# When each token block's mLSTM and GLA preparation is issued in the pipelined chunk loop of the mix phase

A Trainium2 kernel in Tile, reviewed for correctness before it was run.

## The reference

~~~python
import jax
import jax.numpy as jnp
from jax import lax
import numpy as np
D_MODEL = 1024
BATCH = 1
SEQ = 1024
DEPTH = 1
DEC_BATCH = 8
DEC_SEQ = 8
PAST_LEN = 8192
PAGE_SIZE = 128
N_META = 16
CONV_W = 4
CHUNK = 64
LRU_W = 256
LRU_BLOCKS = 4
LRU_BD = LRU_W // LRU_BLOCKS
LRU_C = 8.0
ML_H = 4
ML_D = 96
ML_W = ML_H * ML_D
GLA_H = 4
GLA_DK = 48
GLA_DV = 96
GLA_KW = GLA_H * GLA_DK
GLA_VW = GLA_H * GLA_DV
GLA_RANK = 16
GLA_TAU = 16.0
MIX_W = LRU_W + ML_W + GLA_VW
IN_SIZES = (LRU_W, LRU_W, ML_W, ML_W, GLA_KW, GLA_KW, GLA_VW, GLA_VW, GLA_RANK)
D_IN = 2 * LRU_W + 2 * ML_W + 2 * GLA_KW + 2 * GLA_VW + GLA_RANK
D_FF = 2816
EPS = 1e-6
kernel_name = 'hymba_style_rglru_mlstm_gla_macaron_step'
def _split_points():
    pts, acc = [], 0
    for s in IN_SIZES[:-1]:
        acc += s
        pts.append(acc)
    return pts
def rmsnorm(x, g):
    x32 = x.astype(jnp.float32)
    y = x32 * lax.rsqrt(jnp.mean(x32 * x32, axis=-1, keepdims=True) + EPS)
    return (y * g.astype(jnp.float32)).astype(x.dtype)
def head_rmsnorm(h, g):
    Bsz, L, H, Dh = h.shape
    y = h * lax.rsqrt(jnp.mean(h * h, axis=-1, keepdims=True) + EPS)
    return y.reshape(Bsz, L, H * Dh) * g.astype(jnp.float32)
def swiglu(x, w1, w3, w2):
    return (jax.nn.silu(x @ w1) * (x @ w3)) @ w2
def causal_conv(u, buf, w, b):
    L = u.shape[1]
    ext = jnp.concatenate([buf.astype(u.dtype), u], axis=1)
    out = ext[:, 0:L] * w[0]
    for j in range(1, CONV_W):
        out = out + ext[:, j:j + L] * w[j]
    return out + b, ext[:, ext.shape[1] - (CONV_W - 1):]
def rglru(x, h0, wa, ba, wx, bx, lam):
    Bsz, L, _ = x.shape
    xb = x.reshape(Bsz, L, LRU_BLOCKS, LRU_BD)
    r = jax.nn.sigmoid(jnp.einsum('blni,nij->blnj', xb, wa).reshape(Bsz, L, LRU_W) + ba)
    ig = jax.nn.sigmoid(jnp.einsum('blni,nij->blnj', xb, wx).reshape(Bsz, L, LRU_W) + bx)
    log_a = -LRU_C * r * jax.nn.softplus(-lam)
    a = jnp.exp(log_a)
    bterm = jnp.sqrt(-jnp.expm1(2.0 * log_a)) * (ig * x)
    bterm = bterm.at[:, 0].add(a[:, 0] * h0)
    def combine(left, right):
        a1, b1 = left
        a2, b2 = right
        return a1 * a2, a2 * b1 + b2
    _, hs = lax.associative_scan(combine, (a, bterm), axis=1)
    return hs, hs[:, -1]
def mlstm_chunk(state, inp):
    C = state[0].astype(jnp.float32)
    n = state[1].astype(jnp.float32)
    m = state[2].astype(jnp.float32)
    q, k, v, li, lf = inp
    T = q.shape[1]
    causal = jnp.tril(jnp.ones((T, T), dtype=bool))
    qs = q * (ML_D ** -0.5)
    b = jnp.cumsum(lf, axis=1).transpose(0, 2, 1)
    lih = li.transpose(0, 2, 1)
    dmat = jnp.where(causal, b[..., :, None] - b[..., None, :] + lih[..., None, :], -jnp.inf)
    m_inter = b + m[..., None]
    m_t = jnp.maximum(m_inter, jnp.max(dmat, axis=-1))
    w_intra = jnp.exp(dmat - m_t[..., None])
    w_inter = jnp.exp(m_inter - m_t)
    s = jnp.einsum('bthd,bshd->bhts', qs, k) * w_intra
    num = (jnp.einsum('bhts,bshe->bthe', s, v)
           + jnp.einsum('bthd,bhde->bthe', qs, C) * w_inter.transpose(0, 2, 1)[..., None])
    den = jnp.sum(s, axis=-1) + w_inter * jnp.einsum('bthd,bhd->bht', qs, n)
    denom = jnp.maximum(jnp.abs(den), jnp.exp(-m_t)).transpose(0, 2, 1)[..., None]
    h = num / denom
    m_new = m_t[..., -1]
    wk = jnp.exp(b[..., -1:] - b + lih - m_new[..., None])
    decay = jnp.exp(b[..., -1] + m - m_new)
    C_new = decay[..., None, None] * C + jnp.einsum('bhs,bshd,bshe->bhde', wk, k, v)
    n_new = decay[..., None] * n + jnp.einsum('bhs,bshd->bhd', wk, k)
    return (C_new, n_new, m_new), h
def gla_chunk(S, inp):
    S = S.astype(jnp.float32)
    q, k, v, lg = inp
    T = q.shape[1]
    causal = jnp.tril(jnp.ones((T, T), dtype=bool))
    bc = jnp.cumsum(lg, axis=1)
    diff = jnp.where(causal[None, :, :, None, None], bc[:, :, None] - bc[:, None, :], -jnp.inf)
    A = jnp.einsum('bthk,bshk,btshk->bhts', q, k, jnp.exp(diff))
    o = jnp.einsum('bhts,bshv->bthv', A, v) + jnp.einsum('bthk,bhkv->bthv', q * jnp.exp(bc), S)
    last = bc[:, -1]
    S_new = jnp.exp(last)[..., None] * S + jnp.einsum('bshk,bshv->bhkv', k * jnp.exp(last[:, None] - bc), v)
    return S_new, o
def run_chunked(chunk_fn, state, inputs, prompt):
    if not prompt:
        return chunk_fn(state, inputs)
    state, out_meta = chunk_fn(state, tuple(a[:, :N_META] for a in inputs))
    rest = tuple(a[:, N_META:] for a in inputs)
    Bsz, L = rest[0].shape[0], rest[0].shape[1]
    nc = L // CHUNK
    chunks = tuple(a.reshape((Bsz, nc, CHUNK) + a.shape[2:]).swapaxes(0, 1) for a in rest)
    state, outs = lax.scan(chunk_fn, state, chunks)
    out_rest = outs.swapaxes(0, 1).reshape((Bsz, L) + outs.shape[3:])
    return state, jnp.concatenate([out_meta, out_rest], axis=1)
def mix(h, st, lp, prompt):
    f32 = jnp.float32
    lru_h, lru_conv, m_C, m_n, m_m, m_conv, g_S = st
    Bsz, L, _ = h.shape
    z = h @ lp['w_in']
    u_r, g_r, u_m, z_m, q_g, k_g, v_g, g_g, a_lr = jnp.split(z, _split_points(), axis=-1)
    xr, lru_conv_new = causal_conv(u_r, lru_conv, lp['lru_conv_w'], lp['lru_conv_b'])
    hr, lru_h_new = rglru(xr.astype(f32), lru_h.astype(f32), lp['lru_wa'], lp['lru_ba'],
                          lp['lru_wx'], lp['lru_bx'], lp['lru_lambda'].astype(f32))
    y_r = jax.nn.gelu(g_r.astype(f32)) * hr
    cm, m_conv_new = causal_conv(u_m, m_conv, lp['ml_conv_w'], lp['ml_conv_b'])
    cm = jax.nn.silu(cm.astype(f32))
    cmh = cm.reshape(Bsz, L, ML_H, ML_D)
    umh = u_m.astype(f32).reshape(Bsz, L, ML_H, ML_D)
    mq = jnp.einsum('blhd,hde->blhe', cmh, lp['ml_wq'])
    mk = jnp.einsum('blhd,hde->blhe', cmh, lp['ml_wk'])
    mv = jnp.einsum('blhd,hde->blhe', umh, lp['ml_wv'])
    gin = jnp.concatenate([mq.reshape(Bsz, L, ML_W), mk.reshape(Bsz, L, ML_W), mv.reshape(Bsz, L, ML_W)], axis=-1)
    gates = gin @ lp['ml_w_if'] + lp['ml_b_if']
    li = gates[..., :ML_H]
    lf = jax.nn.log_sigmoid(gates[..., ML_H:])
    (m_C_new, m_n_new, m_m_new), hm = run_chunked(
        mlstm_chunk, (m_C.astype(f32), m_n.astype(f32), m_m.astype(f32)), (mq, mk, mv, li, lf), prompt)
    y_m = jax.nn.sigmoid(z_m.astype(f32)) * (head_rmsnorm(hm, lp['ml_norm_g']) + lp['ml_skip'] * cm)
    gq = q_g.astype(f32).reshape(Bsz, L, GLA_H, GLA_DK) * (GLA_DK ** -0.5)
    gk = k_g.astype(f32).reshape(Bsz, L, GLA_H, GLA_DK)
    gv = v_g.astype(f32).reshape(Bsz, L, GLA_H, GLA_DV)
    lg = (jax.nn.log_sigmoid(a_lr.astype(f32) @ lp['gla_w_up'] + lp['gla_b_up']) / GLA_TAU).reshape(Bsz, L, GLA_H, GLA_DK)
    g_S_new, og = run_chunked(gla_chunk, g_S.astype(f32), (gq, gk, gv, lg), prompt)
    y_g = head_rmsnorm(og, lp['gla_norm_g']) * jax.nn.silu(g_g.astype(f32))
    y = jnp.concatenate([y_r, y_m, y_g], axis=-1).astype(h.dtype) @ lp['w_out']
    return y, (lru_h_new, lru_conv_new, m_C_new, m_n_new, m_m_new, m_conv_new, g_S_new)
def trunk(x, states, lps, prompt):
    new_states = []
    for l in range(DEPTH):
        lp = lps[l]
        x = x + 0.5 * swiglu(rmsnorm(x, lp['ffn1_norm_g']), lp['ffn1_w1'], lp['ffn1_w3'], lp['ffn1_w2'])
        y, st = mix(rmsnorm(x, lp['mix_norm_g']), states[l], lp, prompt)
        x = x + y
        x = x + 0.5 * swiglu(rmsnorm(x, lp['ffn2_norm_g']), lp['ffn2_w1'], lp['ffn2_w3'], lp['ffn2_w2'])
        new_states.append(st)
    stacked = [jnp.stack([s[i] for s in new_states]) for i in range(7)]
    return x, stacked
def setup_inputs(seed: int = 0) -> dict:
    key = jax.random.key(seed)
    ks = iter(jax.random.split(key, 64))
    f32 = jnp.float32
    def nrm(shape, scale):
        return jax.random.normal(next(ks), shape, f32) * scale
    def gain(shape):
        return 1.0 + nrm(shape, 0.02)
    u = jax.random.uniform(next(ks), (DEPTH, LRU_W), f32, minval=0.9, maxval=0.999)
    s = u ** (1.0 / LRU_C)
    lru_lambda = jnp.log(s) - jnp.log1p(-s)
    ml_b_if = jnp.concatenate([nrm((DEPTH, ML_H), 0.1),
                               jax.random.uniform(next(ks), (DEPTH, ML_H), f32, minval=3.0, maxval=6.0)], axis=-1)
    return {
        'x_prompt': nrm((BATCH, SEQ, D_MODEL), 1.0),
        'x_sample': nrm((DEC_BATCH, DEC_SEQ, D_MODEL), 1.0),
        'state_lru_h': nrm((DEPTH, DEC_BATCH, LRU_W), 0.5),
        'state_lru_conv': nrm((DEPTH, DEC_BATCH, CONV_W - 1, LRU_W), 1.0),
        'state_mlstm_C': nrm((DEPTH, DEC_BATCH, ML_H, ML_D, ML_D), 1.0),
        'state_mlstm_n': jnp.abs(nrm((DEPTH, DEC_BATCH, ML_H, ML_D), 1.0)),
        'state_mlstm_m': nrm((DEPTH, DEC_BATCH, ML_H), 1.0),
        'state_mlstm_conv': nrm((DEPTH, DEC_BATCH, CONV_W - 1, ML_W), 1.0),
        'state_gla_S': nrm((DEPTH, DEC_BATCH, GLA_H, GLA_DK, GLA_DV), 0.3),
        'meta_tokens': nrm((N_META, D_MODEL), 1.0),
        'ffn1_norm_g': gain((DEPTH, D_MODEL)),
        'ffn1_w1': nrm((DEPTH, D_MODEL, D_FF), D_MODEL ** -0.5),
        'ffn1_w3': nrm((DEPTH, D_MODEL, D_FF), D_MODEL ** -0.5),
        'ffn1_w2': nrm((DEPTH, D_FF, D_MODEL), D_FF ** -0.5),
        'mix_norm_g': gain((DEPTH, D_MODEL)),
        'w_in': nrm((DEPTH, D_MODEL, D_IN), D_MODEL ** -0.5),
        'lru_conv_w': nrm((DEPTH, CONV_W, LRU_W), CONV_W ** -0.5),
        'lru_conv_b': nrm((DEPTH, LRU_W), 0.02),
        'lru_wa': nrm((DEPTH, LRU_BLOCKS, LRU_BD, LRU_BD), LRU_BD ** -0.5),
        'lru_ba': nrm((DEPTH, LRU_W), 0.02),
        'lru_wx': nrm((DEPTH, LRU_BLOCKS, LRU_BD, LRU_BD), LRU_BD ** -0.5),
        'lru_bx': nrm((DEPTH, LRU_W), 0.02),
        'lru_lambda': lru_lambda,
        'ml_conv_w': nrm((DEPTH, CONV_W, ML_W), CONV_W ** -0.5),
        'ml_conv_b': nrm((DEPTH, ML_W), 0.02),
        'ml_wq': nrm((DEPTH, ML_H, ML_D, ML_D), ML_D ** -0.5),
        'ml_wk': nrm((DEPTH, ML_H, ML_D, ML_D), ML_D ** -0.5),
        'ml_wv': nrm((DEPTH, ML_H, ML_D, ML_D), ML_D ** -0.5),
        'ml_w_if': nrm((DEPTH, 3 * ML_W, 2 * ML_H), (3 * ML_W) ** -0.5),
        'ml_b_if': ml_b_if,
        'ml_norm_g': gain((DEPTH, ML_W)),
        'ml_skip': gain((DEPTH, ML_W)),
        'gla_w_up': nrm((DEPTH, GLA_RANK, GLA_KW), GLA_RANK ** -0.5),
        'gla_b_up': nrm((DEPTH, GLA_KW), 0.1),
        'gla_norm_g': gain((DEPTH, GLA_VW)),
        'w_out': nrm((DEPTH, MIX_W, D_MODEL), MIX_W ** -0.5),
        'ffn2_norm_g': gain((DEPTH, D_MODEL)),
        'ffn2_w1': nrm((DEPTH, D_MODEL, D_FF), D_MODEL ** -0.5),
        'ffn2_w3': nrm((DEPTH, D_MODEL, D_FF), D_MODEL ** -0.5),
        'ffn2_w2': nrm((DEPTH, D_FF, D_MODEL), D_FF ** -0.5),
        'final_norm_g': gain((D_MODEL,)),
    }
def reference(x_prompt, x_sample, state_lru_h, state_lru_conv, state_mlstm_C, state_mlstm_n,
              state_mlstm_m, state_mlstm_conv, state_gla_S, meta_tokens,
              ffn1_norm_g, ffn1_w1, ffn1_w3, ffn1_w2, mix_norm_g, w_in,
              lru_conv_w, lru_conv_b, lru_wa, lru_ba, lru_wx, lru_bx, lru_lambda,
              ml_conv_w, ml_conv_b, ml_wq, ml_wk, ml_wv, ml_w_if, ml_b_if, ml_norm_g, ml_skip,
              gla_w_up, gla_b_up, gla_norm_g, w_out,
              ffn2_norm_g, ffn2_w1, ffn2_w3, ffn2_w2, final_norm_g):
    f32 = jnp.float32
    lps = [dict(ffn1_norm_g=ffn1_norm_g[l], ffn1_w1=ffn1_w1[l], ffn1_w3=ffn1_w3[l], ffn1_w2=ffn1_w2[l],
                mix_norm_g=mix_norm_g[l], w_in=w_in[l],
                lru_conv_w=lru_conv_w[l], lru_conv_b=lru_conv_b[l], lru_wa=lru_wa[l], lru_ba=lru_ba[l],
                lru_wx=lru_wx[l], lru_bx=lru_bx[l], lru_lambda=lru_lambda[l],
                ml_conv_w=ml_conv_w[l], ml_conv_b=ml_conv_b[l], ml_wq=ml_wq[l], ml_wk=ml_wk[l],
                ml_wv=ml_wv[l], ml_w_if=ml_w_if[l], ml_b_if=ml_b_if[l], ml_norm_g=ml_norm_g[l],
                ml_skip=ml_skip[l], gla_w_up=gla_w_up[l], gla_b_up=gla_b_up[l], gla_norm_g=gla_norm_g[l],
                w_out=w_out[l], ffn2_norm_g=ffn2_norm_g[l], ffn2_w1=ffn2_w1[l], ffn2_w3=ffn2_w3[l],
                ffn2_w2=ffn2_w2[l]) for l in range(DEPTH)]
    Bp = x_prompt.shape[0]
    meta = jnp.broadcast_to(meta_tokens.astype(x_prompt.dtype)[None], (Bp, N_META, D_MODEL))
    xp = jnp.concatenate([meta, x_prompt], axis=1)
    zero_state = (jnp.zeros((Bp, LRU_W), f32), jnp.zeros((Bp, CONV_W - 1, LRU_W), f32),
                  jnp.zeros((Bp, ML_H, ML_D, ML_D), f32), jnp.zeros((Bp, ML_H, ML_D), f32),
                  jnp.zeros((Bp, ML_H), f32), jnp.zeros((Bp, CONV_W - 1, ML_W), f32),
                  jnp.zeros((Bp, GLA_H, GLA_DK, GLA_DV), f32))
    xp, p_new = trunk(xp, [zero_state for _ in range(DEPTH)], lps, True)
    y_prompt = rmsnorm(xp, final_norm_g)[:, N_META:]
    s_states = [(state_lru_h[l], state_lru_conv[l], state_mlstm_C[l], state_mlstm_n[l],
                 state_mlstm_m[l], state_mlstm_conv[l], state_gla_S[l]) for l in range(DEPTH)]
    xs, s_new = trunk(x_sample, s_states, lps, False)
    y_sample = rmsnorm(xs, final_norm_g)
    return (y_prompt, y_sample,
            p_new[0], p_new[1], p_new[2], p_new[3], p_new[4], p_new[5], p_new[6],
            s_new[0], s_new[1], s_new[2], s_new[3], s_new[4], s_new[5], s_new[6])
_first_inputs = setup_inputs
def setup_inputs(seed=0):
    import zlib
    import numpy as np
    out = dict(_first_inputs(seed))
    spreads = {}
    factors = {'ffn1_norm_g': 4.761,
     'lru_ba': 8.0,
     'lru_bx': 8.0,
     'ml_norm_g': 8.0,
     'ml_skip': 8.0,
     'gla_norm_g': 8.0,
     'ffn2_norm_g': 7.791,
     'final_norm_g': 2.892}
    for name, (base, spread) in spreads.items():
        noise = np.random.default_rng([zlib.crc32(name.encode()), seed]).standard_normal(out[name].shape)
        drawn = base * np.exp(spread * noise) if base else spread * noise
        out[name] = jnp.asarray(drawn.astype(out[name].dtype))
    for name, factor in factors.items():
        out[name] = (out[name] * factor).astype(out[name].dtype)
    return out
_narrow_inputs = setup_inputs
def setup_inputs(seed=0):
    out = dict(_narrow_inputs(seed))
    wider = {'ml_norm_g': 7.69, 'ml_skip': 11.8, 'gla_norm_g': 7.12, 'final_norm_g': 3.26}
    for name, times in wider.items():
        mean = out[name].mean()
        out[name] = (mean + times * (out[name] - mean)).astype(out[name].dtype)
    return out
_drawn_inputs = setup_inputs
def setup_inputs(seed=0):
    import zlib
    import numpy as np
    out = dict(_drawn_inputs(seed))
    spreads = {}
    factors = {}
    for name, (base, spread) in spreads.items():
        noise = np.random.default_rng([zlib.crc32(name.encode()), seed]).standard_normal(out[name].shape)
        drawn = base * np.exp(spread * noise) if base else spread * noise
        out[name] = jnp.asarray(drawn.astype(out[name].dtype))
    for name, factor in factors.items():
        out[name] = (out[name] * factor).astype(out[name].dtype)
    return out
~~~

## The kernel before

This version deadlocked:

~~~text
DeadlockException: Deadlock detected!
Tile kT_10507 (needed by I-10516, InstTensorCopy from kernel.py::556) is waiting for a slot of tag 'kT' (without tag= or offset=, a tile's tag is its name) of pool 'mt' (bufs=3); all of that tag's slots are held by kT_10469, kT_10488, kT_9757.
Tile stg_13093 (needed by I-13094, InstDMACopy from kernel.py::1028) is waiting for a slot of tag 'stg' (without tag= or offset=, a tile's tag is its name) of pool 'mt' (bufs=3); all of that tag's slots are held by stg_13000, stg_13029, stg_13064.
Tile v1_10508 (needed by I-10525, InstMemset from kernel.py::559) is waiting for a slot of tag 'v1' (without tag= or offset=, a tile's tag is its name) of pool 'mt' (bufs=3); all of that tag's slots are held by v1_10470, v1_10489, v1_9758.
Tile pli_10531 (needed by I-10533, InstMatmult from kernel.py::570) is waiting for a slot of tag 'm' of pool 'p2m' (bufs=2); all of that tag's slots are held by pk_10511, pk_10517.
Tile cs24_11483 (needed by I-11484, InstTensorCopy from kernel.py::457) is waiting for a slot of tag 'cs24' (without tag= or offset=, a tile's tag is its name) of pool 'mt' (bufs=2); all of that tag's slots are held by cs24_11455, cs24_11469.
Tile z_11404 (needed by I-11405, InstDMACopy from kernel.py::745) is waiting for a slot of tag 'z' (without tag= or offset=, a tile's tag is its name) of pool 'mt' (bufs=1); all of that tag's slots are held by z_11115.
[cut]
~~~

Parts that the change does not touch are left out, as marked.

~~~python
from contextlib import ExitStack
import concourse.bass as bass
import concourse.tile as tile
from concourse import mybir
from concourse._compat import with_exitstack
F32 = mybir.dt.float32
F32R = mybir.dt.float32r
BF16 = mybir.dt.bfloat16
I32 = mybir.dt.int32
AF = mybir.ActivationFunctionType
OP = mybir.AluOpType
AX = mybir.AxisListType
PSUM = bass.MemoryType.PSUM
D = 1024
FF = 2816
NFB = FF // 128
T = 1104
EPS = 1e-6
NB = [336, 384, 384]
OFF = [0, 336, 720]
CHUNKS = [[(0, 80), (80, 128), (208, 128)], [(0, 128), (128, 128), (256, 128)], [(0, 128), (128, 128), (256, 128)]]
NSEG = 8
GELU_C = 0.7978845608028654
BOOST = 2500
@with_exitstack
def tile_step(ctx, tc, A, O):
    nc = tc.nc
    V, S, G, PE = nc.vector, nc.scalar, nc.gpsimd, nc.tensor
    cst = ctx.enter_context(tc.tile_pool(name="cst", bufs=1))
    big = ctx.enter_context(tc.tile_pool(name="big", bufs=1))
    wp = ctx.enter_context(tc.tile_pool(name="wp", bufs=3))
    psum = {}
    def psum_phase(ph, name, na, ny):
        psum["a"] = ph.enter_context(tc.tile_pool(name=name + "a", bufs=na, space=PSUM, reuse_waits="tile"))
        if ny:
            psum["y"] = ph.enter_context(tc.tile_pool(name=name + "y", bufs=ny, space=PSUM, reuse_waits="tile"))
    def pa(name):
        return psum["a"].tile([128, 512], F32, tag="a", name=name)
    def py(name):
        return psum["y"].tile([128, 512], F32, tag="y", name=name)
    def C(shape, name, dt=F32):
        return cst.tile(shape, dt, tag=name, name=name)
# ... lines 43 to 79 left out
    def slot(kind, b):
        return big.tile([128, 8, NB[b]], F32R, tag=f"{kind}{b}", name=f"{kind}{b}")
# ... lines 82 to 84 left out
    def rsq(tp, v, p, n, tag=""):
        y = tp.tile([128, 4], F32, tag="rsy" + tag, name="rsy")[:p, :n]
        a = tp.tile([128, 4], F32, tag="rsa" + tag, name="rsa")[:p, :n]
# ... lines 88 to 102 left out
    def square(tp, X, b, k):
        n = NB[b]
        if k == 0:
            sums[b] = tp.tile([128, 384], F32, tag="acc", name="acc", bufs=2)[:, :n]
            S.activation(sums[b], X[:, 0, :n], AF.Square)
        else:
            s = tp.tile([128, 384], F32, tag="sq", name="sq")[:, :n]
            S.activation(s, X[:, k, :n], AF.Square)
            V.tensor_tensor(sums[b], sums[b], s, OP.add)
    def rstd(tp, b, ss=None):
        v = tp.tile([128, 4], F32, tag="rsv", name="rsv")
# ... lines 114 to 125 left out
    def rstd_bc(tp, b, ss=None):
# ... lines 127 to 129 left out
        for j, (o, m) in enumerate(CHUNKS[b]):
            d = tp.tile([128, 128], F32, tag="dg", name="dg")
            V.tensor_scalar(d[:m, :m], ident[:m, :m], y[:m, j : j + 1], None, OP.mult)
            PE.matmul(q[:, o : o + m], ones[:m, :], d[:m, :m], start=True, stop=True)
        rb[b] = big.tile([128, n], F32, tag=f"rb{b}", name=f"rb{b}")
        S.copy(rb[b], q[:, :n])
    rb = {}
    def wload(*parts):
        raw = wp.tile([128, 8, 128], F32, tag="raw", name="wraw")
# ... lines 139 to 143 left out
        hi = wp.tile([128, 8, 128], F32R, tag="whi", name="whi")
        lo = wp.tile([128, 8, 128], F32R, tag="wlo", name="wlo")
# ... lines 146 to 153 left out
    def ffn(tp, X, w1, w3, w2, done):
        GRP = 2
        w1r = w1.rearrange("(k p) f -> p k f", p=128)
        w3r = w3.rearrange("(k p) f -> p k f", p=128)
        for f0 in range(0, NFB, GRP):
            hs = {}
            for f in range(f0, f0 + GRP):
                u1 = wload((0, 128, w1r[:, :, f * 128 : f * 128 + 128]))
                u3 = wload((0, 128, w3r[:, :, f * 128 : f * 128 + 128]))
                for b in range(3):
# ... lines 164 to 167 left out
                    t1 = tp.tile([128, 384], F32, tag="w0", name="t1")[:, :n]
                    t3 = tp.tile([128, 384], F32, tag="w1", name="t3")[:, :n]
                    h = tp.tile([128, 384], F32, tag="w2", name="h")[:, :n]
# ... lines 171 to 175 left out
                    hh = tp.tile([128, 384], F32R, tag=f"hh{f - f0}{b}", name="hh", bufs=1)
                    hl = tp.tile([128, 384], F32R, tag=f"hl{f - f0}{b}", name="hl", bufs=1)
# ... lines 178 to 197 left out
    def w_out(bs, out):
        ys = {}
        for b in bs:
            n = NB[b]
            ys[b] = (slot("sh", b), slot("sl", b))
            for k in range(8):
                t = wp.tile([128, 8, 128], F32, tag="raw", name="yraw").rearrange("p k c -> p (k c)")[:, :n]
# ... lines 205 to 213 left out
    PIECES = {
# ... lines 215 to 221 left out
    def mix(ph):
        psum_phase(ph, "p2", 2, 0)
        pools = {
            k: ph.enter_context(tc.tile_pool(name="p2" + k, bufs=n, space=PSUM, reuse_waits="tile"))
            for k, n in (("m", 2), ("n", 1), ("g", 2), ("h", 1))
        }
        def bank(k):
            return lambda name: pools[k].tile([128, 512], F32, tag=k, name=name)
        pm, pn2, pg1, pg2 = (bank(k) for k in "mngh")
        mc = ph.enter_context(tc.tile_pool(name="mc", bufs=1, reuse_waits="tile"))
        mt = ph.enter_context(tc.tile_pool(name="mt", bufs=2, reuse_waits="tile"))
        def K(shape, name, dt=F32):
            return mc.tile(shape, dt, tag=name, name=name)
        def U(shape, tag, bufs=None, dt=F32):
            return mt.tile(shape, dt, tag=tag, name=tag, bufs=bufs)
# ... lines 237 to 392 left out
        def unit(nm, i):
# ... lines 394 to 401 left out
            for b in range(3):
# ... lines 403 to 405 left out
                st = U([128, 384], "stg", 3)[:, :n]
                if nm == "qk" and i < 2:
                    V.scalar_tensor_tensor(st, p[:, :n], 48**-0.5, rb[b], OP.mult, OP.mult)
                else:
# ... lines 410 to 462 left out
        def lru(b):
# ... lines 464 to 506 left out
            if b != 1:
                k, src = (8, hs8) if b == 0 else (1, hcar[:, :, None])
                for c in range(2):
# ... lines 510 to 513 left out
                    nc.scalar.dma_start(O["p_h" if b else "s_h"][:, 128 * c : 128 * c + 128], t[:k])
        def mprep(b):
            n = NB[b]
            um = U([128, 3, 388], "um", 1)
# ... lines 518 to 591 left out
            for j, (o, m) in enumerate(CHUNKS[b]):
# ... lines 593 to 600 left out
                else:
                    if j == 0:
                        mp = mcar
                    else:
                        c = 15 if (b == 0 and j == 1) else o - 1
                        mp = mm[:, c : c + 1]
                    V.tensor_scalar(rows[32:36, o : o + m], bb[:, o : o + m], -1.0, mp, OP.mult, OP.add)
# ... lines 608 to 611 left out
        def m1(b, j, prep):
            cm, rows, kTs, v1s = prep
            o, m = CHUNKS[b][j]
            kT, v1 = kTs[j], v1s[j]
# ... lines 616 to 644 left out
            P = U([128, 4, 128], "wP", 2)
# ... lines 646 to 725 left out
        def m3(b, j, x):
# ... lines 727 to 752 left out
            nc.sync.dma_start(yd[:, 2:5, OFF[b] + o : OFF[b] + o + m], y[:, :, :m])
            if b == 2 and j == 2:
                nc.sync.dma_start(O["p_C"].rearrange("h d e -> d h e"), c1[:, :, 0:96])
                pn = pn2("pn")
# ... lines 757 to 760 left out
        def to_f(pool, src, m):
# ... lines 762 to 765 left out
            return p
        def gprep(b):
            n = NB[b]
            alr = U([128, 384], "gr", 1)
# ... lines 770 to 810 left out
                bv = bcc[:, :, :lim].rearrange("p a (n r) -> p a n r", r=2 * hs)
                V.tensor_tensor(dv, bv, bv[:, :, :, hs : hs + 1].to_broadcast([128, 2, nb, 2 * hs]), OP.subtract)
                S.activation(dv[:, :, :, hs:], dv[:, :, :, hs:], AF.Exp)
                S.activation(dv[:, :, :, :hs], dv[:, :, :, :hs], AF.Exp, scale=-1.0)
                kE = H2()
                V.tensor_tensor(kE[:, :, :lim], k[:, :, :lim], d[:, :, :lim], OP.mult)
                qE = H2().rearrange("p a (h t) -> p a h t", h=2)
                for a in range(2):
                    V.tensor_tensor(
                        qE[:, a, :, : nb * hs].rearrange("p h (n r) -> p h n r", r=hs),
                        qb[:, a, :, :lim].rearrange("p h (n r) -> p h n r", r=2 * hs)[:, :, :, hs:],
                        dv[:, a, None, :, hs:].to_broadcast([128, 2, nb, hs]),
                        OP.mult,
                    )
                return kE, qE
            def put(dst, p):
                S.copy(dst.rearrange("p (a h) t -> p a h t", a=2), p)
            def pred(p, hs):
                msk = lev[hs][:m, None, :half].bitcast(I32).to_broadcast([m, 4, half]).rearrange("p h (n r) -> p h n r", r=hs)
                src = p.rearrange("p a h t -> p (a h) t")[:m, :, :half].rearrange("p h (n r) -> p h n r", r=hs)
                V.copy_predicated(at[:m, :, :m].rearrange("p h (n r) -> p h n r", r=2 * hs)[:, :, :, hs:], msk, src)
            if m == 128:
                nb64 = U([128, 2], "nb64")
                V.tensor_scalar(nb64, bcc[:, :, 64], -1.0, None, OP.mult)
                d, kE, qE = H2(), H2(), H2().rearrange("p a (h t) -> p a h t", h=2)
                for a in range(2):
                    S.activation(d[:, a, 0:65], bcc[:, a, 0:65], AF.Exp, scale=-1.0, bias=bcc[:, a, 64:65])
                    V.tensor_tensor(kE[:, a, 0:65], k[:, a, 0:65], d[:, a, 0:65], OP.mult)
                d = H2()
                for a in range(2):
                    S.activation(d[:, a, 64:128], bcc[:, a, 64:128], AF.Exp, bias=nb64[:, a : a + 1])
                    V.tensor_tensor(
                        qE[:, a], qb[:, a, :, 64:128], d[:, a, None, 64:128].to_broadcast([128, 2, 64]), OP.mult
                    )
                p = pA()
                for a in range(2):
                    PE.matmul(p[0:65, a, :, 0:64], kE[:, a, 0:65], qE[:, a], start=True, stop=True)
                put(at[0:65, :, 64:128], p[0:65, :, :, 0:64])
                kE, qE = level(32, 128)
                p = pA()
                for i in range(2):
                    for a in range(2):
                        PE.matmul(
                            p[64 * i : 64 * i + 33, a, :, 0:32], kE[:, a, 64 * i : 64 * i + 33],
                            qE[:, a, :, 32 * i : 32 * i + 32], start=True, stop=True,
                        )
                for i in range(2):
                    r0, r1 = 64 * i, 64 * i + 33
                    put(at[r0:r1, :, r1 - 1 : r1 + 31], p[r0:r1, :, :, 0:32])
                p = pA()
                for a in range(2):
                    PE.matmul(p[0:32, a, :, 0:1], k[:, a, 0:32], qb[:, a, :, 0:1], start=True, stop=True)
                put(at[0:1, :, 0:1], p[0:1, :, :, 0:1])
                lv = (16, 8, 4, 2)
            else:
                kE, qE = level(8, 16)
                p = pA()
                for a in range(2):
                    PE.matmul(p[0:9, a, :, 0:8], kE[:, a, 0:9], qE[:, a, :, 0:8], start=True, stop=True)
                put(at[0:9, :, 8:16], p[0:9, :, :, 0:8])
                p = pA()
                for a in range(2):
                    PE.matmul(p[:m, a, :, 0:10], k[:, a, :], qb[:, a, :, 0:80:8], start=True, stop=True)
                V.copy_predicated(
                    at[:m, :, 0:80:8], lev0[:m, None, :].bitcast(I32).to_broadcast([m, 4, 10]),
                    p.rearrange("p a h t -> p (a h) t")[:m, :, 0:10],
                )
                lv = (4, 2)
            for hs in lv:
                kE, qE = level(hs, m)
                p = pA()
                for a in range(2):
                    PE.matmul(p[:m, a, :, :half], kE[:, a, :m], qE[:, a, :, :half], start=True, stop=True)
                pred(p, hs)
            k2, d = H2(), H2()
            V.tensor_tensor(d[:, :, :half], bcc[:, :, 1::2], bcc[:, :, 0::2], OP.subtract)
            S.activation(d[:, :, :half], d[:, :, :half], AF.Exp)
            V.tensor_tensor(k2[:, :, 0:m:2], k[:, :, 0::2], d[:, :, :half], OP.mult)
            G.tensor_copy(k2[:, :, 1:m:2], k[:, :, 1::2])
            p = pA()
            for a in range(2):
                PE.matmul(p[:m, a, :, :half], k2[:, a, :m], qb[:, a, :, 1:m:2], start=True, stop=True)
            pred(p, 1)
            qe, kl, klT = U([128, 2, 128], "qe", 1), H2(), U([128, 2, 128], "klT", 1)
            S.activation(qe[:, :, :m], bcc, AF.Exp)
            V.tensor_tensor(qe[:, :, :m], qe[:, :, :m], q, OP.mult)
            if m == 128:
                for a in range(2):
                    S.activation(kl[:, a, :], bcc[:, a, :], AF.Exp, scale=-1.0, bias=bcc[:, a, 127:128])
            else:
                for a in range(2):
                    V.tensor_scalar(kl[:, a, 0:16], bcc[:, a, 0:16], -1.0, bcc[:, a, 15:16], OP.mult, OP.add)
                    V.tensor_tensor(
                        kl[:, a, 16:80].rearrange("p (s r) -> p s r", r=8),
                        bcc[:, a, 23:80:8, None].to_broadcast([128, 8, 8]),
                        bcc[:, a, 16:80].rearrange("p (s r) -> p s r", r=8),
                        OP.subtract,
                    )
                S.activation(kl[:, :, :80], kl[:, :, :80], AF.Exp)
            V.tensor_tensor(kl[:, :, :m], kl[:, :, :m], k, OP.mult)
            p = pg1("pkl").rearrange("p (a t) -> p a t", a=4)
            for a in range(2):
                PE.transpose(p[:m, a, :], kl[:, a, :m], ident)
            S.copy(klT[:m], p[:m, 0:2, :])
            return to, m, bcc, at, v, qe, klT
        def g2(b, j, x):
            to, m, bcc, at, v, qe, klT = x
            o_ = G4()
            if m == 128:
                el = U([128, 2], "el")
                S.activation(el, bcc[:, :, 127], AF.Exp)
                pO = pg2("pO")[:, 0:384].rearrange("p (h e) -> p h e", h=4)
                for a in range(2):
                    PE.matmul(pO[:, 2 * a : 2 * a + 2, :], qe[:, a, :], s1[:, a], start=True, stop=False)
                    for i in range(2):
                        h = 2 * a + i
                        PE.matmul(pO[:, h, :], at[:, h, :], v[:, h * 96 : h * 96 + 96], start=False, stop=i == 1)
                S.copy(o_, pO)
                pS = pg2("pSg")[:, 0:384].rearrange("p (a e) -> p a e", a=2)
                for a in range(2):
                    PE.matmul(pS[:, a, :], klT[:, a, :], v[:, a * 192 : a * 192 + 192], start=True, stop=True)
                for a in range(2):
                    for i in range(2):
                        r = slice(64 * i, 64 * i + 64)
                        V.scalar_tensor_tensor(
                            s1[r, a, i, :], s1[r, a, i, :], el[r, a : a + 1], pS[r, a, i * 96 : i * 96 + 96], OP.mult, OP.add
                        )
            else:
                el8 = U([128, 2, 8], "el8", 1)
                S.activation(el8, bcc[:, :, 23:80:8], AF.Exp)
                for a in range(2):
                    ssm = U([128, 8, 97], "sm", 1)[:, :, 0:96]
                    G.memset(ssm, 0.0)
                    for i in range(2):
                        nc.scalar.dma_start(
                            ssm[64 * i : 64 * i + 48], A["state_gla_S"][:, 2 * a + i].rearrange("s k v -> k s v")
                        )
                    V.tensor_copy(
                        bass.AP(tensor=qxt.tensor, offset=qxt.offset + 16, ap=[qxt.ap[0], [88, 8], [1, 8]]),
                        qe[:, a, 16:80].rearrange("p (s r) -> p s r", r=8),
                    )
                    for i in range(2):
                        h = 2 * a + i
                        r = slice(64 * i, 64 * i + 64)
                        po = (pg2, pg1)[i]("pO")[:m, 0:96]
                        for s in range(8):
                            PE.matmul(po, qxt[r, s, :], ssm[r, s, :], start=s == 0, stop=False)
                        PE.matmul(po, at[:m, h, :m], v[:m, h * 96 : h * 96 + 96], start=False, stop=True)
                        S.copy(o_[:m, h, :], po)
                    V.tensor_tensor(ssm, ssm, el8[:, a, :, None].to_broadcast([128, 8, 96]), OP.mult)
                    for s0, n_ in ((0, 5), (5, 4)):
                        pc1 = pg1("pc1")[:, 0 : 96 * n_].rearrange("p (s e) -> p s e", e=96)
                        for i in range(2):
                            h = 2 * a + i
                            r = slice(64 * i, 64 * i + 64)
                            vx = U([128, 5, 97], "vx", 1)[:, :n_, 0:96]
                            V.tensor_tensor(
                                vx[:m], v[:m, None, h * 96 : h * 96 + 96].to_broadcast([m, n_, 96]),
                                segm[:m, s0 : s0 + n_, None].to_broadcast([m, n_, 96]), OP.mult,
                            )
                            PE.matmul(pc1[r], klT[:m, a, r], vx[:m], start=True, stop=True)
                            if s0 == 0:
                                S.copy(s1[r, a, i, :], pc1[r, 0, :])
                        if s0 == 0:
                            V.tensor_tensor(ssm[:, 0:4, :], ssm[:, 0:4, :], pc1[:, 1:5], OP.add)
                        else:
                            V.tensor_tensor(ssm[:, 4:8, :], ssm[:, 4:8, :], pc1, OP.add)
                    for i in range(2):
                        nc.sync.dma_start(O["s_S"][:, 2 * a + i].rearrange("s k v -> k s v"), ssm[64 * i : 64 * i + 48])
            return to, m, o_
        def g3(b, j, x):
            to, m, o_ = x
            sq = G4()
            S.activation(sq[:m], o_[:m], AF.Square)
            ss = U([128, 4], "ssg")[:m]
            V.tensor_reduce(ss, sq[:m], AX.X, OP.add)
            V.tensor_scalar(ss, ss, 1.0 / 96.0, EPS, OP.mult, OP.add)
            rr = rsq(mt, ss, m, 4, "g")
            on = sq
            for h in range(4):
                S.mul(on[:m, h, :], o_[:m, h, :], rr[:, h : h + 1])
            g = U([128, 3, 128], "g", 1)
            nc.sync.dma_start(g[:, :, :m], zd["g"][:, :, to : to + m])
            p = to_f(pg2, on, m)
            y = GT().rearrange("p (k t) -> p k t", k=3)
            V.tensor_tensor(y[:, :, :m], g[:, :, :m], p[:, 0:3, :m], OP.mult)
            nc.sync.dma_start(yd[:, 5:8, to : to + m], y[:, :, :m])
            if b == 2 and j == 2:
                for a in range(2):
                    for i in range(2):
                        nc.sync.dma_start(O["p_S"][2 * a + i], s1[64 * i : 64 * i + 48, a, i, :])
        for nm in ("ur", "gr", "um"):
            for i in range(zd[nm].shape[1]):
                unit(nm, i)
        for nm in ("qk", "v", "z", "g"):
            for i in range(zd[nm].shape[1]):
                unit(nm, i)
        with tc.high_priority(offset=BOOST):
            for b in range(3):
                lru(b)
            prep = {0: (mprep(0), gprep(0))}
            x3 = None
            for c in range(9):
                b, j = divmod(c, 3)
                mp, bc = prep[b]
                xm, xg = m1(b, j, mp), g1(b, j, bc)
                if x3:
                    m3(*x3[0])
                    g3(*x3[1])
                if j == 1 and b < 2:
                    prep[b + 1] = (mprep(b + 1), gprep(b + 1))
                x3 = (b, j, m2(b, j, xm)), (b, j, g2(b, j, xg))
            m3(*x3[0])
            g3(*x3[1])
        def out01(b, d, p):
            n = NB[b]
            x = U([128, 384], "stg", 3)[:, :n]
            nc.sync.dma_start(x, xdr[b][:, d, :n])
            V.tensor_tensor(x, x, p, OP.add)
            nc.sync.dma_start(xdr2[b][:, d, :n], x)
        w_out([0, 1], out01)
    with ExitStack() as ph:
        xp = ph.enter_context(tc.tile_pool(name="x1", bufs=1))
        tp = ph.enter_context(tc.tile_pool(name="t1", bufs=2))
        psum_phase(ph, "p1", 4, 4)
        X = [xp.tile([128, 8, NB[b]], F32, tag=f"x{b}", name=f"x{b}") for b in range(3)]
        for b in range(3):
            ss = tp.tile([128, 4], F32, tag="ss", name="ss")
            if b == 0:
                V.memset(ss, 1.0)
            for j, (o, m) in enumerate(CHUNKS[b]):
                xt = wp.tile([128, 1024], F32, tag="raw", name="xt")
                if b == 0 and j == 0:
                    nc.sync.dma_start(xt[0:16, :], A["meta_tokens"])
                    nc.sync.dma_start(xt[16:80, :], A["x_sample"])
                else:
                    s0 = OFF[b] + o - 80
                    nc.sync.dma_start(xt, A["x_prompt"][s0 : s0 + 128, :])
                for q in range(2):
                    p = pa("xps").rearrange("p (k t) -> p k t", k=4)
                    for k in range(4):
                        PE.transpose(p[:, k, :m], xt[:m, (4 * q + k) * 128 : (4 * q + k + 1) * 128], ident[:m, :m])
                    if q == 0:
                        S.copy(X[b][:, 4 * q : 4 * q + 4, o : o + m], p[:, :, :m])
                    else:
                        V.tensor_copy(X[b][:, 4 * q : 4 * q + 4, o : o + m], p[:, :, :m])
                sq = wp.tile([128, 1024], F32, tag="whi", name="xsq")
                S.activation(sq[:m], xt[:m], AF.Square, accum_out=ss[:m, j : j + 1])
            if b == 0:
                pv = py("pv")
                PE.transpose(pv[:, :8], vs1, ident[:8, :8])
                V.tensor_copy(g1, pv[:, :8])
            for k in range(8):
                xsplit(X[b], b, k, "ffn1_norm_g")
            rstd_bc(tp, b, ss)
        pv = py("pv")
        PE.transpose(pv[:, :128], vs, ident)
        V.tensor_copy(vec, pv[:, :128])
        def done(b, k):
            xsplit(X[b], b, k, "mix_norm_g")
            square(tp, X[b], b, k)
            if k == 7:
                nc.sync.dma_start(xdr[b][:, :, : NB[b]], X[b])
                rstd_bc(tp, b)
        ffn(tp, X, A["ffn1_w1"], A["ffn1_w3"], A["ffn1_w2"], done)
    with ExitStack() as ph:
        mix(ph)
    with ExitStack() as ph:
        xp = ph.enter_context(tc.tile_pool(name="x3", bufs=1, reuse_waits="tile"))
        tp = ph.enter_context(tc.tile_pool(name="t3", bufs=2, reuse_waits="tile"))
        psum_phase(ph, "p3", 4, 4)
        X = [xp.tile([128, 8, NB[b]], F32, tag=f"x{b}", name=f"x{b}") for b in range(3)]
        for b in range(2):
            nc.sync.dma_start(X[b], xdr2[b][:, :, : NB[b]])
            for k in range(8):
                xsplit(X[b], b, k, "ffn2_norm_g")
                square(tp, X[b], b, k)
            rstd_bc(tp, b)
        nc.sync.dma_start(X[2], xdr[2])
        def out2(b, d, p):
            V.tensor_tensor(X[2][:, d, :], X[2][:, d, :], p, OP.add)
        w_out([2], out2)
        for k in range(8):
            xsplit(X[2], 2, k, "ffn2_norm_g")
            square(tp, X[2], 2, k)
        rstd_bc(tp, 2)
        def done(b, k):
            n = NB[b]
            square(tp, X[b], b, k)
            S.mul(X[b][:, k, :], X[b][:, k, :], vc("final_norm_g", k))
            if k < 7:
                return
            r = rstd(tp, b)
            for j, (o, m) in enumerate(CHUNKS[b]):
                yt = wp.tile([128, 1024], F32, tag="raw", name="yt")
                for q in range(2):
                    p = pa("yps").rearrange("p (k t) -> p k t", k=4)
                    for k in range(4):
                        PE.transpose(p[:m, k, :], X[b][:, 4 * q + k, o : o + m], ident)
                    y = yt[:m, q * 512 : q * 512 + 512].rearrange("p (k t) -> p k t", k=4)
                    if q:
                        V.tensor_scalar(y, p[:m], r[:m, j : j + 1], None, OP.mult)
                    else:
                        S.mul(y, p[:m], r[:m, j : j + 1])
                if b == 0 and j == 0:
                    nc.sync.dma_start(O["y_sample"], yt[16:80, :])
                else:
                    s0 = OFF[b] + o - 80
                    nc.sync.dma_start(O["y_prompt"][s0 : s0 + 128, :], yt)
        ffn(tp, X, A["ffn2_w1"], A["ffn2_w3"], A["ffn2_w2"], done)
_INS = [
    "x_prompt", "x_sample", "state_lru_h", "state_lru_conv", "state_mlstm_C", "state_mlstm_n", "state_mlstm_m",
    "state_mlstm_conv", "state_gla_S", "meta_tokens", "ffn1_norm_g", "ffn1_w1", "ffn1_w3", "ffn1_w2", "mix_norm_g",
    "w_in", "lru_conv_w", "lru_conv_b", "lru_wa", "lru_ba", "lru_wx", "lru_bx", "lru_lambda", "ml_conv_w",
    "ml_conv_b", "ml_wq", "ml_wk", "ml_wv", "ml_w_if", "ml_b_if", "ml_norm_g", "ml_skip", "gla_w_up", "gla_b_up",
    "gla_norm_g", "w_out", "ffn2_norm_g", "ffn2_w1", "ffn2_w3", "ffn2_w2", "final_norm_g",
]
_FLAT = {
    "x_prompt": (1024, 1024), "x_sample": (64, 1024), "state_lru_h": (8, 256), "state_lru_conv": (24, 256),
    "state_mlstm_C": (8, 4, 96, 96), "state_mlstm_n": (32, 96), "state_mlstm_m": (8, 4),
    "state_mlstm_conv": (24, 384), "state_gla_S": (8, 4, 48, 96), "meta_tokens": (16, 1024),
    "ffn1_norm_g": (1024,), "ffn1_w1": (1024, 2816), "ffn1_w3": (1024, 2816), "ffn1_w2": (2816, 1024),
    "mix_norm_g": (1024,), "w_in": (1024, 2448), "lru_conv_w": (1024,), "lru_conv_b": (256,),
    "lru_wa": (4, 64, 64), "lru_ba": (256,), "lru_wx": (4, 64, 64), "lru_bx": (256,), "lru_lambda": (256,),
    "ml_conv_w": (1536,), "ml_conv_b": (384,), "ml_wq": (4, 96, 96), "ml_wk": (4, 96, 96), "ml_wv": (4, 96, 96),
    "ml_w_if": (1152, 8), "ml_b_if": (8,), "ml_norm_g": (384,), "ml_skip": (384,), "gla_w_up": (16, 192),
    "gla_b_up": (192,), "gla_norm_g": (384,), "w_out": (1024, 1024), "ffn2_norm_g": (1024,),
    "ffn2_w1": (1024, 2816), "ffn2_w3": (1024, 2816), "ffn2_w2": (2816, 1024), "final_norm_g": (1024,),
}
_OUTS = [
    ("y_prompt", (1024, 1024), (1, 1024, 1024)), ("y_sample", (64, 1024), (8, 8, 1024)),
    ("p_h", (1, 256), (1, 1, 256)), ("p_lconv", (3, 256), (1, 1, 3, 256)), ("p_C", (4, 96, 96), (1, 1, 4, 96, 96)),
    ("p_n", (4, 96), (1, 1, 4, 96)), ("p_m", (1, 4), (1, 1, 4)), ("p_mconv", (3, 384), (1, 1, 3, 384)),
    ("p_S", (4, 48, 96), (1, 1, 4, 48, 96)),
    ("s_h", (8, 256), (1, 8, 256)), ("s_lconv", (24, 256), (1, 8, 3, 256)),
    ("s_C", (8, 4, 96, 96), (1, 8, 4, 96, 96)), ("s_n", (32, 96), (1, 8, 4, 96)), ("s_m", (8, 4), (1, 8, 4)),
    ("s_mconv", (24, 384), (1, 8, 3, 384)), ("s_S", (8, 4, 48, 96), (1, 8, 4, 48, 96)),
]
def kernel(**inputs):
    import numpy as _np
    import concourse.bacc as _bacc
    import concourse.tile as _tile
    from concourse import mybir as _mybir
    from concourse.bass_utils import run_bass_kernel_spmd as _run
    nc = _bacc.Bacc("TRN2", target_bir_lowering=False, num_devices=1, dynamic_dma_scratch_size=1024)
    arrays, ins, outs = {}, {}, {}
    for name in _INS:
        a = _np.ascontiguousarray(inputs[name]).reshape(_FLAT[name])
        arrays[f"in_{name}_dram"] = a
        ins[name] = nc.dram_tensor(f"in_{name}_dram", a.shape, _mybir.dt.from_np(a.dtype), kind="ExternalInput").ap()
    for name, shape, _ in _OUTS:
        outs[name] = nc.dram_tensor(f"out_{name}_dram", shape, F32, kind="ExternalOutput").ap()
    with _tile.TileContext(nc) as tc:
        tile_step(tc, ins, outs)
    r = _run(nc, [arrays], core_ids=[0])
    return tuple(r.results[0][f"out_{name}_dram"].reshape(full) for name, _, full in _OUTS)
~~~

## The change

The mix phase runs nine chunks in three blocks as a software pipeline: `m1`/`g1` of a chunk, then `m3`/`g3` of the previous chunk, then `m2`/`g2` of the chunk. The change issues a block's `mprep` and `gprep` at its own first chunk (`j == 0`) instead of in the middle of the block before. Each block's per-chunk tiles, such as the three `kT` and three `v1`, are then requested only after the previous block's `m1`/`m2` have used theirs. The three-slot tags suffice, and the arithmetic is unchanged.

~~~diff
--- before.py
+++ after.py
@@ -1007,19 +1007,19 @@
                 unit(nm, i)
         with tc.high_priority(offset=BOOST):
             for b in range(3):
                 lru(b)
-            prep = {0: (mprep(0), gprep(0))}
+            prep = {}
             x3 = None
             for c in range(9):
                 b, j = divmod(c, 3)
+                if j == 0:
+                    prep[b] = (mprep(b), gprep(b))
                 mp, bc = prep[b]
                 xm, xg = m1(b, j, mp), g1(b, j, bc)
                 if x3:
                     m3(*x3[0])
                     g3(*x3[1])
-                if j == 1 and b < 2:
-                    prep[b + 1] = (mprep(b + 1), gprep(b + 1))
                 x3 = (b, j, m2(b, j, xm)), (b, j, g2(b, j, xg))
             m3(*x3[0])
             g3(*x3[1])
         def out01(b, d, p):
~~~

## The check

The check is the build for the chip, then a run in the instruction-level simulator with its race detector on. The run must end, and the outputs must be finite and agree with the reference within bounds. The ways it can end:

A. it passes
B. a data race: two accesses to the same memory (SBUF, PSUM or DRAM) that nothing orders, a PSUM bank conflict among them
C. a semaphore race: a wait that different increments can meet, or an increment or clear that is not ordered with a wait and can change what the wait sees
D. deadlock or hang: instructions wait on each other for ever, whether the build finds the cycle, the simulator stops, or the run times out
E. NaN or inf turns up in an output or on the way
F. wrong values: finite, but they differ from the reference by more than the check allows
G. a read of memory that was never written or still holds another tile's data, or an access out of bounds
H. the build refuses the kernel: no space, an operand or instruction that the hardware rules do not allow, or a check of the builder such as low-precision accumulation
I. the chip stops the program with an error

## The review, before the run

**The old cycle.** `mprep(1)` used to be issued at c=1, before `m1(0,2)`. It asks for three `kT` and three `v1`, and both tags have 3 slots. The report shows `kT_10469`, `kT_10488` and `kT_9757` holding them. By its number the last is block 0's chunk-2 tile, whose reader `m1(0,2)` came later in the code. The stuck copy kept its `pk` bank, so `pli` could not get a slot of tag `m` (2 banks). Later `m` tiles queue behind `pli`, which closes the loop. The `z`, `cs24` and `stg` lines fit waits downstream of this.

**Test for the new order.** Slots of a tag are granted in code order. If executing the code strictly in order never needs a slot whose release lies later, the earliest unfinished instruction can always proceed. So it is enough to count tiles live at each request.

**c=0.** `mprep(0)`, `gprep(0)`, `m1`, `g1`, `m2`, `g2` come in the same sequence as before.

**c=3 and c=6.** The order is now `m2(b,2)`, `g2(b,2)`, `mprep(b+1)`, `gprep(b+1)`, `m1`, `g1`, `m3(b,2)`, `g3(b,2)`.
- `kT`, `v1`: `m1` unpacks them, and their use should end in `m1`/`m2`. All three chunks of block b have passed both calls, so 0 are live and 3 are requested against 3 slots.
- `cm`: `m3(b,2)` presumably still reads the old one for the skip term, so two must coexist. The old trace shows that two can coexist: `mprep(1)` had already written `kT` tiles, which derive from block 1's `cm`, while `m3(0,2)` was pending. At `mprep(2)`, `cm(0)` is free because `m3(0,2)` ran at c=3.
- `rows` and `bcc`: the visible readers are `m1`, `g1` and `g2`, all issued before the next prep. One slot would do unless a hidden part of `m3` reads `rows`.
- `um` (1) and `alr` (tag `gr`, 1): local to prep as far as shown.
- `qe`, `klT` (1 each): last read in `g2(b,2)`, before `g1(b+1,0)`.
- `z`, `g` (1 each): requested and consumed inside one `m3` or `g3`.
- PSUM: 2+2+1+2+1 = 8 banks, unchanged. `g2` copies `pO` to `o_` and leaves nothing in a bank.

**Least trustworthy place.** The `m2(b,2)` result and `o_ = G4()` now stay live across `mprep(b+1)` and `gprep(b+1)`. In the old order `m3`/`g3` had just retired the previous results there. If a hidden line of `gprep` takes temporaries from the `G4`/`GT` tag, `o_` occupies one slot. With 2 slots and two simultaneous temporaries, `g3(b,2)` could not release in time. The visible `gprep` temporary uses tag `gr`, and `g3` itself needs `sq` beside a live `o_`, so there are at least two slots. One temporary would fit. The `m2` result is a similar unknown, but steady state already keeps it live across the next `m1`.

**Values.** `mcar` appears only in `mprep`; the visible updates of `s1` are in `g2`, and `c1` should likewise belong to `m2`. Block order is the same, so the carries are unchanged. `prep[b]` is filled at `j == 0` before `mp, bc = prep[b]` in all three blocks, with no missing key and no double call. The final `m3`/`g3` still drains chunk 8.

**PSUM groups.** In `pO`, the second `start=True` shares the bank with the `a=0` columns. By the Trainium skill's PSUM page this clears the whole bank's accumulation bits. The `a=0` group has already had its last matmul (`stop=i == 1`), so nothing is lost. The `pc1[r]` halves lie in different quadrants.

**Races, space, uninitialised reads.** No tile, shape or access pattern changed, and Tile derives the waits from the new order. For m=80, `kl` columns 0:16 and 16:80 are both written before the Exp over `:80`. The m=128 path writes `qE` in full and `kE`, `d` over the ranges it reads.

The remaining doubt is hidden tag sharing, plus code the earlier build never reached in simulation.

Chances: A 0.73, B 0.02, C 0.01, D 0.13, E 0.02, F 0.05, G 0.02, H 0.02, I 0.00.

Forecast: A

## The result

The version passed the check.

## Why

**What decides.** The two versions differ only in where `mprep` and `gprep` of a block are issued. The earlier one ended in a `DeadlockException`; this one passed. So the placement was the cause, and no cycle over slots is left in the new order.

**The old cycle, in code order.** For a block b followed by another, `mprep(b)` wrote its three `kT` and three `v1` tiles. Then, at `j == 1`, came `m1(b, 1)` and `mprep(b + 1)`, and only at `j == 2` came `m1(b, 2)`. `m1` picks its tile by `kT, v1 = kTs[j], v1s[j]`, so the third pair of block b was still owed a read when the next block asked for three more.

The report agrees. The numbers 10469, 10488 and 10507 step by 19, which fits the three trips of one `mprep` loop. The first two held slots and the third waited, while `kT_9757`, from an earlier call, held the last of 3 slots. The `v1` line has the same shape. The stalled prep also left `pk_10511` and `pk_10517` in both banks of tag `m`, so `pli_10531` waited, and any later tile of that tag had to queue behind it.

**The new order.** Prep is issued by

`if j == 0:` / `prep[b] = (mprep(b), gprep(b))`

after the previous trip's `m2(b, j, xm)` and `g2(b, j, xg)`. By then all three chunks of the previous block have gone through `m1` and `m2`. If the last reads of the old `kT` and `v1` tiles lie there, which the lines left out do not show but the pass fits, they can be released by code that precedes the request. Three are wanted and three are available.

**Places that could have gone the other way.**
- Results now carried across prep: the `m2` result and `o_ = G4()` stay live until `m3(*x3[0])` and `g3(*x3[1])`, which follow the next block's prep. Had prep needed more slots at once of a tag that these results hold than they leave free, a wait on later code would have returned. The pass shows that no such wait closed a cycle.
- `cm` across blocks: `m3(b, 2)` follows `mprep(b + 1)`. If it reads the old `cm`, two must coexist, and a single slot could have blocked.
- Single-slot tiles: `qe` and `klT` are written in `g1` and last read in `g2`. `g2(b, 2)` precedes `g1(b + 1, 0)`, so one slot is enough.
- Key order: the new call stands before `mp, bc = prep[b]`. One line lower, c=0 would fail on a missing key.
- Values: blocks and chunks run in the same sequence, so the carried states `mcar`, `s1` and `c1` should be updated in the same order. The lines that update `mcar` and `c1` are left out; the pass fits.
- PSUM in `g2`: the second `start=True` into `pO` comes after the first pair's last matmul (`stop=i == 1`). Clearing the accumulation bits there loses no sum.

**Not settled.** Which block's prep stalled is not counted out here, nor through which tile `m1(b, 2)` was held, since part of `m1` and of the report is missing. The slot counts of `cm` and of the `G4` tag are not shown. Giving `kT` and `v1` more slots and keeping the early prep was not run. Neither version's time is shown.

## On a chip

Nothing shown ran on a chip. The Trainium skill's page on ScalarE activation tables' engine, "ScalarE: Activation LUTs", gives measured errors of up to 165 ULP for Exp on hardware over inputs in [1,2), and the GLA code shown takes Exp in many places. The order of slots is fixed at the build and is the same there.

## The review in hindsight

The forecast was right. The deciding step was the rule "If executing the code strictly in order never needs a slot whose release lies later, the earliest unfinished instruction can always proceed", followed by a count of live tiles for the tags in sight, with 0 `kT` live against 3 slots if their use ends in `m1`/`m2`.

It also asked what the new order makes live for longer, not only what it shortens. It named the `m2` result and `o_` across the next prep as the weakest place. The lines that would close that point are left out above; only the pass closes it.

One small flaw is real. "By its number the last is block 0's chunk-2 tile" says more than the number gives. The number shows an earlier `mprep` call; the chunk follows from code order and the reader still outstanding, and the block depends on which prep stalled, which 9757 alone does not give.

## What to carry to other kernels

When a software pipeline prepares the next block early, count for every tag the tiles still owed a use, read or write, at the moment of the new request, and find the line of that last use. If it lies after the request and the slots equal one block's need, the prefetch can deadlock. When the preparation is moved later, repeat the count for the results that now stay live across it.
